# A change to a kernel

A Trainium2 kernel in raw Bass. Each change is traced through the code before it is run; then its result is given, and at the end why.

## The inputs

From the reference program:

~~~python
D_MODEL = 1024
BATCH = 1
SEQ = 256
DEPTH = 2
GRID_W = 64
CTX_LEN = 256
N_MOD = 9
D_FF = 2816
EPS = 1e-6
ROPE_BASE = 10000.0
RET_WIDTH = D_MODEL // 2
RET_HEADS = 4
RET_HEAD_DIM = RET_WIDTH // RET_HEADS
RET_CHUNK = 128
S5_WIDTH = D_MODEL - RET_WIDTH
S5_GROUP = 16
S5_GROUPS = S5_WIDTH // S5_GROUP
S5_STATE = 64
S5_DT_MIN = 0.001
S5_DT_MAX = 0.1
AB_IN_WIDTH = 4 * RET_WIDTH + S5_WIDTH
NA_HEADS = 16
NA_HEAD_DIM = D_MODEL // NA_HEADS
NA_KH_MAX = 8
NA_KW = 16
NA_QBLOCK_W = 16
NA_KSPAN_W = 2 * NA_KW
NEG_INF = -1e30
kernel_name = "hybrid_retention_s5_natten_macaron_dit"
~~~

The reference program's inputs, by name, type and shape:

~~~text
x: float32 [1, 256, 1024]
c: float32 [1, 1024]
ctx: float32 [1, 256, 1024]
c_ctx: float32 [1024]
w_mod: float32 [2, 1024, 9216]
b_mod: float32 [2, 9216]
norm_g: float32 [2, 3, 1024]
ffn_w1: float32 [2, 2, 1024, 5632]
ffn_w2: float32 [2, 2, 2816, 1024]
w_in_ab: float32 [1, 1024, 2560]
w_out_ab: float32 [1, 1024, 1024]
ret_decay_logit: float32 [1, 2, 4]
s5_lam_re: float32 [1, 2, 32, 64]
s5_lam_im: float32 [1, 2, 32, 64]
s5_log_dt: float32 [1, 2, 32]
s5_b_re: float32 [1, 2, 32, 64, 16]
s5_b_im: float32 [1, 2, 32, 64, 16]
s5_c_re: float32 [1, 2, 32, 16, 64]
s5_c_im: float32 [1, 2, 32, 16, 64]
s5_d: float32 [1, 512]
s5_glu_w: float32 [1, 512, 512]
s5_glu_b: float32 [1, 512]
na_w_qkv: float32 [1, 1024, 3072]
na_w_o: float32 [1, 1024, 1024]
na_rpb: float32 [1, 16, 15, 31]
final_g: float32 [1024]
~~~

## The kernel

This version passes the check below. Parts that the changes do not touch are left out, as marked.

~~~python
from contextlib import ExitStack
import numpy as np
import concourse.bass as bass
from concourse import mybir
F32 = mybir.dt.float32
F32R = mybir.dt.float32r
ALU = mybir.AluOpType
ACT = mybir.ActivationFunctionType
AX = mybir.AxisListType
P = 128
D = 1024
KT = D // P
NCTX = 256
NLAT = 256
T = NCTX + NLAT
HALVES = ((0, 0, NCTX), (1, NCTX, T))
FF = 2816
BLOCKS = (12, 10)
# ... lines 19 to 27 left out
SEGMENTS = (
# ... lines 29 to 33 left out
    + [(f"ffn3.{s}", n) for s, n in (("up0", 12), ("down0", 8), ("up1", 10), ("down1", 8))]
)
BASE, SIZE, ORDER = {}, {}, []
_n = 0
for _name, _count in SEGMENTS:
    BASE[_name], SIZE[_name] = _n, _count
    ORDER.append(_name)
    _n += _count
# ... lines 42 to 48 stand in the diff
    if _name in MOD_BESIDE:
        MOD_LOADS[_name] = tuple(_at)
        for _slot in range(MOD_BESIDE[_name][1]):
# ... lines 52 to 92 left out
def weight_tiles(x):
    tiles = np.zeros((TILES, P, 2048), np.float32)
# ... lines 95 to 103 left out
    w_in = column_tiles(x["w_in_ab"][0], 256)
# ... lines 105 to 109 left out
    for n, segment in enumerate(("na_q", "na_k", "na_v")):
# ... lines 111 to 114 left out
    out = {"tiles": weight_tiles(x)}
# ... lines 116 to 141 left out
    at = hd * RELH * RELW + (5 - p // GRID_W + r) * RELW - 48 + p % GRID_W + c
# ... lines 143 to 145 left out
def program(nc, i, out):
# ... lines 147 to 149 left out
    with ExitStack() as ctx:
        def sem(name):
            return ctx.enter_context(nc.semaphore(name))
        def sbuf(name, shape, dt=F32, scope=ctx):
            return scope.enter_context(nc.sbuf_tensor(name, shape, dt))
# ... lines 155 to 163 left out
        a_hi = sbuf("a_hi", [P, KT, T], F32R)
        a_lo = sbuf("a_lo", [P, KT, T], F32R)
        w_raw = sbuf("w_raw", [P, 2, 2048])
        w_hi = sbuf("w_hi", [P, 2, 2048], F32R)
        w_lo = sbuf("w_lo", [P, 2, 2048], F32R)
# ... lines 169 to 174 left out
        modv = sbuf("modv", [P, 2 * CHUNKS, 2])
        mod_acc = sbuf("mod_acc", [P, 2, 2, 2])
# ... lines 177 to 182 stand in the diff
        gate = sbuf("gate", [P, 2, KT])
        kint = sbuf("kint", [P, 32], mybir.dt.int32)
        sbuf("rows_gap", [P, 16])
        ps_all = ctx.enter_context(nc.psum_tensor("ps_all", [P, 4, 512], F32))
        ps = [ps_all[:, 2 * n:2 * n + 2] for n in range(2)]
        banks = ctx.enter_context(nc.psum_tensor("banks", [P, 4, 512], F32))
        bank = [banks[:, n] for n in range(4)]
        ps_sum = bank[3]
        glu_to = [[ps[0][:, 0, :], ps[0][:, 1, :]], [bank[2][:], bank[0][:]]]
        with ExitStack() as ffn:
            g_hi = sbuf("g_hi", [P, BLOCKS[0], T], F32R, ffn)
            g_lo = sbuf("g_lo", [P, BLOCKS[0], T], F32R, ffn)
            sil = sbuf("sil", [P, 2, T], F32, ffn)
            gated = sbuf("gated", [P, 2, T], F32, ffn)
# ... lines 197 to 202 stand in the diff
            cond_pad = sbuf("cond_pad", [P, KT, 32], F32, start)
        with ExitStack() as beside_up1:
# ... lines 205 to 208 left out
        with ExitStack() as end:
# ... lines 210 to 255 left out
        cond_ready = sem("cond_ready")
        w_in = [sem("w_in0"), sem("w_in1")]
        hi_ready, lo_ready, hi_half = sem("hi_ready"), sem("lo_ready"), sem("hi_half")
        pe_done = sem("pe_done")
        ps_free = [sem("ps_free0"), sem("ps_free1")]
# ... lines 261 to 267 left out
        sil_ready, g_split = sem("sil_ready"), sem("g_split")
# ... lines 269 to 275 left out
        g_hi_ready, normed_lat = sem("g_hi_ready"), sem("normed_lat")
        dve_chain = sem("dve_chain")
# ... lines 278 to 282 left out
        ret_sem = {n: sem("ret_" + n) for n in (
            "loads", "gam_in", "qk", "swapped", "by_cos", "rope", "gam", "exp1", "slope", "least", "cross", "exp2", "mask", "s", "p", "o",
            "osq", "kept", "gated", "sum", "std", "rstd", "spread", "mixed", "cast", "mix", "y_split", "ymix")}
        na_sem = {n: sem("na_" + n) for n in (
            "bias", "masked", "s", "added", "max", "exp", "recip", "scaled", "turned", "copied", "o",
            "hi", "mix")}
        out_stored = sem("out_stored")
        piece_in, piece_hi, piece_lo, piece_stored = sem("piece_in"), sem("piece_hi"), sem("piece_lo"), sem("piece_stored")
        parts_in = [sem("parts_in0"), sem("parts_in1")]
# ... lines 292 to 297 stand in the diff
        FFN_T0 = (0, 0, 0, NCTX)
        LAST_AT = slice(112, 112 + NLAT)
        FFN_AT = [slice(t0, T) for t0 in FFN_T0[:3]] + [LAST_AT]
        NORM_T0 = (0, 0, 0, 0, 0, NCTX, NCTX)
        AFTER_NORM = ("ffn0.up0", "s5_in", "ffn1.up0", "ffn2.up0", "na_k", "ffn3.up0")
        def split_halves(segment, n):
            return n - BASE["ffn3.up0"] - 1 if segment.startswith("ffn3") else None
        def width(segment):
            if "down" in segment:
                return BLOCKS[int(segment[-1])] * P
            return 4 * 256 if segment == "glu" else 2048
        def g_base(segment):
            return 22 * int(segment[3]) + (BLOCKS[0] if segment.endswith("1") else 0)
        def segment_of(n):
            for s in ORDER:
                if BASE[s] <= n < BASE[s] + SIZE[s]:
                    return s
            return None
# ... lines 316 to 320 left out
        PART_BASE = (0, 1, 3, 5, 7, 9, 10)
# ... lines 322 to 357 left out
        def early(value, n):
            return isinstance(value, int) and value < n
# ... lines 360 to 366 left out
        def piece_at(segment, it, slot):
            if segment == "ffn0.up0" and not early(it, 1) and not (isinstance(it, int) and it == 5):
                return 2 * it + slot - 2
            if segment == "ffn0.up1" and early(it, 2):
                return 2 * it + slot + 8
            return None
        piece_raw = scaled[:].rearrange("p s t -> p (s t)")
        piece_high = normed[:].rearrange("p s t -> p (s t)").bitcast(F32R)
# ... lines 375 to 380 stand in the diff
            return k - 2 if 2 <= k < 6 else None
        def turned_after(k):
# ... lines 383 to 385 left out
        def q_(name):
            return pt[:, STATE.index(name), :]
# ... lines 388 to 390 left out
        def mixer_loads(sp, segment, store_tables):
# ... lines 392 to 398 left out
            if segment == "ret_in":
                sp.wait_ge(pe_done, BASE["s5_in"])
# ... lines 401 to 405 left out
            if segment in BIAS_BESIDE:
                sp.wait_ge(pe_done, BASE["na_k"])
                n = 8 * BIAS_BESIDE.index(segment)
# ... lines 409 to 411 left out
        def _(sp):
            def fetch_mod(segment, it, slot):
                u = mod_at(segment, it, slot)
# ... lines 415 to 420 stand in the diff
            def fetch_weights(n, size, slot):
                if not early(n, 2):
                    sp.wait_ge(lo_ready, n - 1)
                src = i["tiles"][bass.ds(n, 1), :, 0:size].rearrange("a p c -> (a p) c")
                sp.dma_start(w_raw[:, slot, 0:size], src).then_inc(w_in[slot], 16)
# ... lines 426 to 435 left out
            def fetch_parts(j):
                sp.wait_ge(pe_done, BASE["ret_in"] + j - 1)
# ... lines 438 to 441 left out
            def retention_input():
                fetch_weights(BASE["ret_in"] + 1, 2048, 1)
                sp.wait_ge(piece_stored, 32 * PIECES)
                for j in range(2, 8):
                    fetch_parts(j)
                    if j <= 3:
                        sp.wait_ge(lo_ready, BASE["ret_in"] + j - 1)
                        sp.dma_start(w_raw[:, j - 2, 0:width("glu")], i["tiles"][BASE["glu"] + j - 2, :, 0:width("glu")]
                                     ).then_inc(w_in[j - 2], 16)
# ... lines 451 to 507 left out
            for segment in ORDER:
# ... lines 509 to 516 left out
                its = SIZE[segment] // 2
                body(segment, 0, its == 1)
                if segment == "ffn0.up0":
                    sp.wait_ge(mod_ready, FIRST_UNITS)
                if segment == "ffn0.down1":
# ... lines 522 to 528 stand in the diff
                    body(segment, 2, False)
                    body(segment, 3, False)
                    body(segment, 4, True)
                    continue
                if segment == "ffn0.down1":
# ... lines 534 to 556 left out
        def _(act):
            passed = [0]
            def split_hi(n, size, slot, count=1, half=None):
                act.wait_ge(w_in[slot], 8 * (n + 2 - slot) - passed[0])
                if not early(n, 2):
                    act.wait_ge(pe_done, n - 1)
                b = 0 if half is None else size // 2
                if half is not None:
                    nc.scalar.activation(w_hi[:, slot, 0:b], w_raw[:, slot, 0:b], ACT.Copy).then_inc(hi_half, 1)
                nc.scalar.activation(w_hi[:, slot, b:size], w_raw[:, slot, b:size], ACT.Copy).then_inc(hi_ready, count)
            def piece_to_high(p):
                if p is not None:
# ... lines 569 to 573 left out
                    nc.scalar.activation(piece_high, piece_raw, ACT.Copy).then_inc(piece_hi, 1)
            def angles(b):
                S = s5_sem
                if b == 0:
                    act.wait_ge(turn_ready, 1)
                    act.wait_ge(pe_done, BASE["ffn0.up1"])
# ... lines 580 to 587 left out
            def sines(b):
# ... lines 589 to 591 left out
                act.wait_ge(S["abs"], b + 1)
                nc.scalar.activation(early_sin[b % 2], early_sin[b % 2], ACT.Sin, scale=-TWO_PI)
                nc.scalar.activation(early_cos[b % 2], early_cos[b % 2], ACT.Sin, bias=half_pi[:, 0:1],
# ... lines 595 to 600 stand in the diff
                    act.wait_ge(pe_done, BASE[segment] + 2 * it + slot + 1)
                    nc.scalar.activation(sil[:, slot, t0:T], ps[slot][:, 0, t0:T], ACT.Silu).then_inc(sil_ready, 1)
                    act.wait_ge(ps_free[slot], BASE[segment] // 2 + it + 1)
                    g = g_hi[:, bass.ds(2 * it + slot, 1), FFN_AT[int(segment[3])]].rearrange("p a t -> p (a t)")
                    nc.scalar.activation(g, gated[:, slot, t0:T], ACT.Copy).then_inc(g_hi_ready, 1)
                def body(it, last):
                    for slot in range(2):
                        nxt = width(segment) if not (last and slot) else width(segment_of(BASE[segment] + SIZE[segment]))
# ... lines 609 to 617 left out
                if opens:
# ... lines 619 to 621 left out
                    if segment in ("ffn0.up0", "ffn1.up0"):
                        act.wait_ge(cond_in, 16 if segment == "ffn0.up0" else 32)
                        nc.scalar.activation(cond[:], cond[:], ACT.Silu).then_inc(cond_ready, 1)
                if segment == "ffn0.up0":
                    body(1, False)
                if segment == "ffn0.up1":
                    for it in range(SIZE[segment] // 2 - 1):
                        body(it, False)
                else:
# ... lines 631 to 636 stand in the diff
                if per == 1:
                    n = (BASE[last_h_tile(k_norm)] + k - slot) // 2
                else:
                    n = (BASE[last_h_tile(k_norm)] + k // 2) // 2
                act.wait_ge(ps_free[slot if per == 1 else (k // 2) % 2], n + 1)
                act.wait_ge(sq_summed, KT * k_norm + k - 1)
                nc.scalar.activation(sq[:, slot, t0:T], h[:, bass.ds(k, 1), t0:T].rearrange("p a t -> p (a t)"),
                                     ACT.Square).then_inc(sq_ready, 1)
            def down(segment):
                nxt = segment_of(BASE[segment] + SIZE[segment])
                k_norm = NORM_BESIDE.get(segment)
                tiles = SIZE[segment]
                def step(t, slot, first=False):
                    if segment == "ab_out" and t == 0:
# ... lines 651 to 658 stand in the diff
                        else:
                            for m in range(2):
                                square(k_norm, 2 * t - 2 + m, m)
                if segment == "ffn0.down0":
                    for t in range(tiles):
                        step(t, t % 2, t == 0)
                        if t % 2:
                            prepare(t // 2)
                elif segment == "ffn0.down1":
                    act.wait_ge(piece_stored, 32 * PIECES)
                    for t in range(tiles):
                        step(t, t % 2, t == 0)
                        if 1 <= t < 5:
# ... lines 672 to 677 stand in the diff
                    with act.Fori(1, tiles // 2 - 1) as it:
                        for slot in range(2):
                            step(2 * it + slot, slot)
                    step(tiles - 2, 0)
                    step(tiles - 1, 1)
                else:
                    for t in range(tiles):
                        step(t, t % 2, t == 0)
            def halved_norm(k_norm):
                n = BASE[AFTER_NORM[k_norm]]
                last = range(norm_first(k_norm), KT)
                def square_half(k, half):
# ... lines 690 to 693 left out
                    else:
                        act.wait_ge(ps_free[1], n // 2)
# ... lines 696 to 712 left out
                act.wait_ge(w_in[1], 8 * (n + 2) - passed[0])
# ... lines 714 to 817 left out
            def mixer0():
                S, R = s5_sem, ret_sem
                base = BASE["ret_in"]
# ... lines 821 to 1010 left out
        def _(dve):
            chain = [0]
            def link(ins):
                chain[0] += 1
                ins.then_inc(dve_chain, 1)
                dve.wait_ge(dve_chain, chain[0])
            def split_lo(n, size, slot, count=1, half=None):
                b = 0 if half is None else size // 2
                if half is not None:
                    dve.wait_ge(hi_half, half)
                    nc.vector.tensor_tensor(w_lo[:, slot, 0:b], w_raw[:, slot, 0:b],
                                            w_hi[:, slot, 0:b].bitcast(F32), ALU.subtract)
                dve.wait_ge(hi_ready, n + 1)
                nc.vector.tensor_tensor(w_lo[:, slot, b:size], w_raw[:, slot, b:size],
                                        w_hi[:, slot, b:size].bitcast(F32), ALU.subtract).then_inc(lo_ready, count)
            def piece_to_low(p):
                if p is not None:
# ... lines 1028 to 1030 left out
                    nc.vector.tensor_tensor(piece_low, piece_raw, piece_high.bitcast(F32), ALU.subtract).then_inc(piece_lo, 1)
            def mod_unit(u, raw, junk, acc, between=None):
# ... lines 1033 to 1043 left out
                nc.vector.tensor_tensor(modv[:, at, :], mod_acc[:, acc],
                                        bias_mod[:, at].rearrange("p (m a) -> p m a", a=1).broadcast_to([P, 2, 2]),
                                        ALU.add).then_inc(mod_ready, 1)
# ... lines 1047 to 1052 left out
                dve.wait_ge(mod_in[slot], 16 * (MOD_LOADS[segment][slot] + it + 1 - begin))
                mod_unit(u, mod_raw[:, slot], mod_junk, slot, between)
            def fraction(b):
# ... lines 1056 to 1062 stand in the diff
                    dve.wait_ge(sil_ready, g_base(segment) + 2 * it + slot + 1)
                    nc.vector.tensor_tensor(gated[:, slot, t0:T], sil[:, slot, t0:T], ps[slot][:, 1, t0:T],
                                            ALU.mult).then_inc(ps_free[slot], 1)
                def low(j, slot):
                    dve.wait_ge(g_hi_ready, g_base(segment) + j + 1)
                    hi, lo = [x[:, bass.ds(j, 1), FFN_AT[int(segment[3])]].rearrange("p a t -> p (a t)") for x in (g_hi, g_lo)]
                    nc.vector.tensor_tensor(lo, gated[:, slot, t0:T], hi.bitcast(F32), ALU.subtract).then_inc(g_split, 1)
                def body(it, last):
                    for slot in range(2):
                        nxt = width(segment) if not (last and slot) else width(segment_of(BASE[segment] + SIZE[segment]))
# ... lines 1073 to 1089 left out
                if segment in ("ffn0.up0", "ffn1.up0"):
                    dve.wait_ge(cond_ready, 2 if segment == "ffn0.up0" else 3)
# ... lines 1092 to 1101 left out
            def residual(n, slot, at, pair, t0, gated_by=gate):
                dve.wait_ge(pe_done, n + 1)
                for m in range(pair):
                    for half, b, e in halves(t0):
                        ins = nc.vector.scalar_tensor_tensor(
# ... lines 1107 to 1109 left out
                ins.then_inc(ps_free[slot], 1)
            def down(segment):
                f, b = int(segment[3]), int(segment[-1])
                if b == 0:
                    dve.wait_ge(mod_ready, (col(NORM_OF[f], 2) + KT) // 2)
                    for v in range(2):
                        ins = nc.vector.tensor_scalar(gate[:, v, :], modv[:, col(NORM_OF[f], 2):col(NORM_OF[f], 2) + KT, v],
                                                      0.5, None, ALU.mult)
                    link(ins)
                nxt = segment_of(BASE[segment] + SIZE[segment])
                def body(it, last):
                    for slot in range(2):
                        n = BASE[segment] + 2 * it + slot
# ... lines 1123 to 1131 stand in the diff
                            t = 2 * it + slot
                            if 2 <= t < 6:
                                finished(t - 2)
                            if 1 <= t < 5:
                                least(t - 1)
                            if t in (0, 1, 3, 5):
# ... lines 1138 to 1144 stand in the diff
                    with dve.Fori(0, SIZE[segment] // 2 - 1) as it:
                        body(it, False)
                body(SIZE[segment] // 2 - 1, True)
            def halved_norm(k_norm):
                n = BASE[AFTER_NORM[k_norm]]
                g = (k_norm // 3) * 24 + (k_norm % 3) * KT
                def residual_half(half):
                    b, e = HALVES[half][1:]
                    for k in range(norm_first(k_norm), KT):
                        ins = nc.vector.scalar_tensor_tensor(
                            h[:, k, b:e], closing_to(k_norm, k - norm_first(k_norm), half), gate[:, half, k:k + 1],
                            h[:, k, b:e], ALU.mult, ALU.add)
                    ins.then_inc(h_half if half == 0 else ps_free[1], 1)
                def root_mean_half(half):
# ... lines 1159 to 1163 left out
                    nc.vector.tensor_reduce(total[:, 2 * half:2 * half + 2], parts[:, 2 * half:2 * half + 2], AX.X,
                                            ALU.add).then_inc(total_ready, 1)
                    dve.wait_ge(std_ready, PART_BASE[k_norm] + half + 1)
                    nc.vector.reciprocal(rstd[:, 2 * half:2 * half + 2], std[:, 2 * half:2 * half + 2]).then_inc(rstd_ready, 1)
                def scale(k, half):
# ... lines 1169 to 1171 left out
                    nc.vector.scalar_tensor_tensor(ahead[k % 4][:, b:e], h[:, k, b:e], gain[:, half, k:k + 1],
                                                   bank[half][:, b:e], ALU.mult, ALU.mult).then_inc(scaled_ready, 1)
                def low(k, half):
                    b, e = HALVES[half][1:]
                    dve.wait_ge(a_hi_ready, made(k_norm, k, half))
                    nc.vector.scalar_tensor_tensor(a_lo[:, k, b:e], ahead[k % 4][:, b:e],
                                                   modv[:, col(k_norm, 0) + k, half:half + 1],
                                                   a_hi[:, k, b:e].bitcast(F32), ALU.add, ALU.subtract).then_inc(a_ready, 1)
# ... lines 1180 to 1182 left out
                for v in range(2):
                    ins = nc.vector.scalar_tensor_tensor(gain[:, v, :], modv[:, col(k_norm, 1):col(k_norm, 1) + KT, v], 1.0,
# ... lines 1185 to 1213 left out
            def norm(k_norm):
# ... lines 1215 to 1220 left out
                for v in range(2):
                    ins = nc.vector.scalar_tensor_tensor(gain[:, v, :], modv[:, col(k_norm, 1):col(k_norm, 1) + KT, v], 1.0,
# ... lines 1223 to 1226 left out
                def scale(k):
                    if k >= 4:
                        dve.wait_ge(a_ready, KT * PART_BASE[k_norm] + k - 3)
                    for half, b, e in halves(t0):
                        ins = nc.vector.scalar_tensor_tensor(ahead[k % 4][:, b:e], h[:, k, b:e], gain[:, half, k:k + 1],
# ... lines 1232 to 1323 left out
            def finished(hd):
# ... lines 1325 to 1329 left out
                for t in range(2):
                    at = d[:, 0, 384 * t:384 * t + P]
                    ins = nc.vector.tensor_tensor(at, at, const[:, C_IDENT:C_IDENT + P], ALU.add)
                ins.then_inc(R["mask"], 1)
            def prepare(tile):
                S = s5_sem
                mul, add, sub = ALU.mult, ALU.add, ALU.subtract
# ... lines 1337 to 1446 left out
            def mixer0():
                S, R = s5_sem, ret_sem
                mul, add, sub = ALU.mult, ALU.add, ALU.subtract
                base = BASE["ret_in"]
# ... lines 1451 to 1465 left out
                part = [prod[:, 256 * n:256 * n + 256] for n in range(4)]
                def w_products(b, n0, n1):
# ... lines 1468 to 1470 left out
                    for n in range(n0, n1):
                        x, z = BY_PART[n]
                        ins = nc.vector.tensor_tensor(
# ... lines 1474 to 1478 left out
                def w_combine(b, g):
# ... lines 1480 to 1485 left out
                    ins = nc.vector.tensor_tensor(wb[at, :, 0, :, 16 * g:16 * g + 16], o[0], o[1], sub)
                    if g == 1:
                        ins.then_inc(S["w"], 1)
                def c_products(b, n0, n1):
# ... lines 1490 to 1493 left out
                    for n in range(n0, n1):
                        x, z = BY_PART[n]
                        ins = nc.vector.tensor_tensor(
# ... lines 1497 to 1501 left out
                def c_combine(b, g):
# ... lines 1503 to 1507 left out
                    for ri, op in ((0, add), (1, sub)):
                        o = [part[2 * ri + n][at].rearrange("p (q n k) -> p q n k", q=2, n=8) for n in range(2)]
                        ins = nc.vector.tensor_tensor(cp[at, b % 2, :, ri, 1:9, 16 * g:16 * g + 16], o[0], o[1], op)
                    if g == 1:
                        ins.then_inc(S["c"], 1)
                def pair_of_states(pair):
                    b, slot = pair // 2, pair % 2
                    products, combine = (c_products, c_combine) if slot else (w_products, w_combine)
# ... lines 1516 to 1545 left out
                    for ri, op in ((0, sub), (1, add)):
                        ins = nc.vector.tensor_tensor(xs[:, slot, :, ri, 1:P + 1], back[:, 0, :, ri, :], back[:, 1, :, ri, :], op)
# ... lines 1548 to 1584 left out
                    nc.vector.tensor_tensor(heads[:, hd, :], heads[:, hd, :], gs[:, hd, :], mul).then_inc(R["gated"], 1)
# ... lines 1586 to 1599 left out
                for m in range(4):
                    ins = nc.vector.tensor_tensor(a_lo[:, 4 + m, :], y[:, m, :], a_hi[:, 4 + m, :].bitcast(F32), sub)
# ... lines 1602 to 1627 left out
            def pair_down(segment, k_norm, t0):
                nxt = segment_of(BASE[segment] + SIZE[segment])
# ... lines 1630 to 1642 left out
            def mixer1():
# ... lines 1644 to 1672 left out
                def low(tile):
                    dve.wait_ge(N["hi"], tile + 1)
                    nc.vector.tensor_tensor(
                        a_lo[:, tile, LAST_AT].rearrange("p (r c) -> p r c", c=GRID_W),
                        bank[tile % 2][:, 0:NLAT].rearrange("p (r c) -> p r c", c=GRID_W)[:, :, ::-1],
                        a_hi[:, tile, LAST_AT].bitcast(F32).rearrange("p (r c) -> p r c", c=GRID_W),
                        ALU.subtract).then_inc(N["mix"], 1)
# ... lines 1680 to 1712 left out
        def _(pool):
            def add_squares(k_norm):
                t0 = NORM_T0[k_norm]
                pool.wait_ge(sq_summed, KT * k_norm)
                for k in range(1, KT - 2):
# ... lines 1718 to 1720 left out
                    nc.gpsimd.tensor_tensor(sq_acc[:, t0:T], sq[:, 0, t0:T] if k == 1 else sq_acc[:, t0:T],
                                            sq[:, k % 2, t0:T], ALU.add).then_inc(sq_summed, 2 if k == 1 else 1)
            def mixer0():
# ... lines 1724 to 1728 left out
                pool.wait_ge(pe_done, BASE["s5_in"])
# ... lines 1730 to 1732 left out
                for b in range(8):
# ... lines 1734 to 1738 left out
                    for g in range(2):
                        at = slice(64 * g, 64 * g + 64)
                        ins = nc.gpsimd.tensor_tensor(wb[at, :, 1, :, 16 * g:16 * g + 16], o[0][at], o[1][at], ALU.add)
                    ins.then_inc(S["w_im"], 1)
                    pool.wait_ge(S["w_im"], b + 1)
                    if b < 4:
                        for n in (2 * b, 2 * b + 1):
                            pool.wait_ge(ret_sem["swapped"], n + 1)
                            nc.gpsimd.tensor_tensor(qk[:, n, NCTX:T], qk[:, n, NCTX:T], const[:, C_COS:C_COS + NLAT],
# ... lines 1748 to 1753 stand in the diff
            for f in range(4):
                if f == 1:
                    mixer0()
                if f == 3:
# ... lines 1758 to 1763 stand in the diff
            def turn(dst, src, n=P):
                return pe.transpose(dst, src, const[0:n, C_IDENT:C_IDENT + n])
            def three(dst, w, x, start, stop_, before_lo=None):
                pe.matmul(dst, w[1], x[0], start=start, stop=False)
                pe.matmul(dst, w[0], x[0], start=False, stop=False)
# ... lines 1769 to 1775 stand in the diff
                        pe.wait_ge(lo_ready, BASE[segment] + 2 * it + slot + 1)
                        pe.wait_ge(ps_free[slot], BASE[segment] // 2 + it)
                        w = [x[:, slot].rearrange("p (k h f) -> p k h f", k=KT, h=2) for x in (w_hi, w_lo)]
                        for k in range(KT):
                            for m in range(2):
                                mm = three(ps[slot][:, m, t0:T], [x[:, k, m] for x in w],
                                           (a_hi[:, k, FFN_AT[int(segment[3])]], a_lo[:, k, FFN_AT[int(segment[3])]]),
                                           k == 0, k == KT - 1)
                        mm.then_inc(pe_done, 1)
# ... lines 1785 to 1791 left out
            def down(segment):
                f, b = int(segment[3]), int(segment[-1])
                t0, K = FFN_T0[f], BLOCKS[b]
                g_end = g_base(segment) + K
                def tile(it, slot):
                    pe.wait_ge(lo_ready, BASE[segment] + 2 * it + slot + 1)
                    pe.wait_ge(ps_free[slot], BASE[segment] // 2 + it)
# ... lines 1799 to 1805 stand in the diff
                    mm.then_inc(pe_done, 1)
                its = SIZE[segment] // 2
                with pe.Fori(0, its - 1 if closing(segment) else its) as it:
# ... lines 1809 to 1815 left out
            def close(k_norm, K, pair, weights, rows):
                n = BASE[AFTER_NORM[k_norm]] - 1
                first = norm_first(k_norm)
                def part(ks, half):
# ... lines 1820 to 1824 left out
                pe.wait_ge(lo_ready, n + 1)
                pe.wait_ge(ps_free[1], n // 2)
                part(range(K), 0).then_inc(half_done, 1)
# ... lines 1828 to 1859 left out
            def halved_opening(k_norm):
                n = BASE[AFTER_NORM[k_norm]]
                def unit(slot, k, b, e, half):
# ... lines 1863 to 1865 left out
                    for m in range(2):
                        lo = (lambda: pe.wait_ge(a_ready, made(k_norm, k, half))) if slot == 0 and m == 0 else None
# ... lines 1868 to 1972 left out
            def opening(k_norm):
# ... lines 1974 to 1977 left out
                for slot, k in order:
# ... lines 1979 to 1985 left out
                    for m in range(2):
                        lo = (lambda: pe.wait_ge(a_ready, KT * PART_BASE[k_norm] + k + 1)) if slot == 0 and m == 0 else None
# ... lines 1988 to 2314 left out
~~~

## The check

Each version is built for the chip and then run in the instruction-level simulator with its race detector on. The run must end, and the outputs must be finite and agree with the reference within bounds. A version can fail by a data race, a semaphore race, a deadlock, NaN or inf, wrong values, a read of memory that it has not written, or a refusal by the build. The simulator fills memory that was never written with NaN and refuses most reads of bytes that still belong to an earlier tile.

## Change 1, to the kernel above

~~~diff
--- before.py
+++ after.py
@@ -42,7 +42,10 @@
 TILES = _n
 MOD_BESIDE = {"ffn0.up0": (8, 2, 1, 5), "ffn0.down0": (18, 1, 0, 4), "ffn0.up1": (22, 2, 0, 5),
               "ffn1.up0": (32, 2, 1, 5), "ffn1.down0": (42, 1, 0, 4), "ffn1.up1": (46, 2, 0, 5),
-              "ffn2.up0": (56, 2, 1, 5), "ffn2.down0": (66, 1, 0, 4), "ffn2.up1": (70, 2, 0, 1)}
+              "ffn1.down1": (56, 1, 0, 2), "ffn2.up0": (58, 2, 1, 5), "ffn2.down1": (68, 1, 0, 4)}
+SEVEN = ("ffn2.up1",)
+BEFORE_SEVEN = ("ffn2.down0",)
+AFTER_SEVEN = ("ffn2.down1",)
 MOD_LOADS = {}
 _at = [0, 0]
 for _name in ORDER:
@@ -177,6 +180,8 @@
         gain = sbuf("gain", [P, 2, KT])
         sq = sbuf("sq", [P, 2, T])
         sq_acc = sbuf("sq_acc", [P, T])
+        with ExitStack() as beside_stat:
+            last_token_lo = sbuf("last_token_lo", [P, 4, NCTX], F32R, beside_stat)
         stat = sbuf("stat", [P, 2 * 2 * 2 * (P + 1)])
         scaled = sbuf("scaled", [P, 2, T])
         normed = sbuf("normed", [P, 2, T])
@@ -197,6 +202,8 @@
             with ExitStack() as mod:
                 mod_raw = sbuf("mod_raw", [P, 2, 2, D], F32, mod)
                 mod_junk = sbuf("mod_junk", [P, 2, D], mybir.dt.bfloat16, mod)
+            with ExitStack() as seven:
+                token_sums = sbuf("token_sums", [P, 5, 4, NCTX], F32R, seven)
         with ExitStack() as start:
             start_w = sbuf("start_w", [P, KT, KT, 2 * P], F32, start)
             start_row = sbuf("start_row", [P, 2, 2 * P], F32, start)
@@ -292,6 +299,15 @@
         mask_kept = [sem(f"mask_kept{n}") for n in range(4)]
         mask_in = [sem(f"mask_in{n}") for n in range(4)]
         turn_ready = sem("turn_ready")
+        op_hi, OP_HI_AT = start_even, KT // 2
+        op_lo, OP_LO_AT = start_product, KT
+        op_sum, OP_SUM_AT = start_gain, KT
+        op_done, OP_DONE_AT = start_turned, KT
+        token_raw, TOKEN_RAW_AT = start_copied, KT
+        token_hi, TOKEN_HI_AT = start_hi, 4
+        token_lo, TOKEN_LO_AT = start_lo, 5
+        op_gated, OP_GATED_AT = normed_lat, KT
+        op_copied, OP_COPIED_AT = cond_ready, 3
         table_kept = [sem("table_kept0"), sem("table_kept1")]
         table_in = [sem("table_in0"), sem("table_in1")]
         NORM_OF = (0, 2, 3, 5)
@@ -375,6 +391,36 @@
         piece_low = sq[:].rearrange("p s t -> p (s t)").bitcast(F32R)
         score_bank = [banks[:, 2:4, :], ps_all[:, 0:2, :]]
         PAIRS = UNITS // 2
+        REGION = (0, 1, 3, 2, 4, 7, 6)
+        SUM_OF = {2: 0, 3: 1, 4: 2, 6: 3}
+        w_sums = [scaled[:, 0], scaled[:, 1], normed[:, 0], normed[:, 1]]
+        outs = sq[:].rearrange("p s t -> p (s t)")
+        below, above = slice(0, 4), slice(4, 8)
+        ctx_at, lat_at = slice(0, NCTX), slice(NCTX, T)
+        rows_of = [(a_hi[:, below, ctx_at], a_lo[:, below, ctx_at]), (a_hi[:, above, ctx_at], a_lo[:, above, ctx_at]),
+                   (token_sums[:, 0], token_sums[:, 1]), (token_sums[:, 2], token_sums[:, 3]), (token_sums[:, 4], last_token_lo[:]),
+                   (a_hi[:, below, lat_at], a_lo[:, below, lat_at]), (a_hi[:, above, lat_at], a_lo[:, above, lat_at])]
+        TOKEN_SUMS = (2, 3, 4, 5)
+        def ring(w, j, i):
+            r = (7 * j + i + 1) % 8
+            return w[:].rearrange("p s c -> p (s c)")[:, 512 * r:512 * r + 512].rearrange("p (k f) -> p k f", k=4)
+        def block_of(slot, output, part):
+            return w_raw[:, slot].rearrange("p (a k h f) -> p a k h f", a=2, k=4, h=2)[:, part, :, output]
+        def operand(j, i):
+            if i in SUM_OF:
+                return w_sums[SUM_OF[i]].rearrange("p (k f) -> p k f", k=4)
+            return block_of(j % 2, *{0: (0, 0), 1: (0, 1), 5: (1, 1)}[i])
+        def products(slot):
+            return (ps_all if slot == 0 else banks)[:].rearrange("p a t -> p (a t)")
+        def region(slot, r, n=1):
+            return products(slot)[:, 256 * r:256 * (r + n)]
+        def wait_product(engine, segment, j, i):
+            if i == 6:
+                engine.wait_ge(pe_done, BASE[segment] + j + 1)
+            else:
+                engine.wait_ge(op_done, OP_DONE_AT + 60 * SEVEN.index(segment) + 6 * j + i + 1)
+        def raw_tokens(x):
+            return x[:].rearrange("p s t -> p (s t)").rearrange("p (k t) -> p k t", k=4)
         def pair_of(j):
             return j // 2, j % 2, 2 * (j % 2)
         def beside_first(k):
@@ -415,6 +461,8 @@
                 if u is None:
                     return
                 per, begin = MOD_BESIDE[segment][1:3]
+                if segment in AFTER_SEVEN and early(it, 1):
+                    sp.wait_ge(pe_done, BASE[segment])
                 sp.wait_ge(mod_ready, u if per == 1 or early(it, begin + 1) else u - 1)
                 src = i["w_mod"][bass.ds(u, 1)].rearrange("a p c -> (a p) c")
                 sp.dma_start(mod_raw[:, slot].rearrange("p a c -> p (a c)"), src).then_inc(mod_in[slot], 16)
@@ -522,7 +570,7 @@
                     sp.wait_ge(mod_ready, 32)
                     sp.dma_start(b_raw[:].rearrange("p n c k -> p (n c k)"), i["s5_b"]).then_inc(s5_sem["loads"], 16)
                     sp.dma_start(c_in[:].rearrange("p n c k -> p (n c k)"), i["s5_c"]).then_inc(s5_sem["loads"], 16)
-                peeled = segment in ("ffn0.up0", "ffn0.up1")
+                peeled = segment in ("ffn0.up0", "ffn0.up1", "ffn1.down1")
                 if peeled:
                     body(segment, 1, False)
                 if segment == "ffn0.up1":
@@ -595,6 +643,9 @@
                                      scale=-TWO_PI).then_inc(S["tables"], 1)
                 nc.scalar.activation(warm[:], eps[:], ACT.Silu)
             def up(segment):
+                if segment in SEVEN:
+                    seven_up(segment)
+                    return
                 t0 = FFN_T0[int(segment[3])]
                 opens = segment in AFTER_NORM
                 def finish(it, slot):
@@ -631,6 +682,57 @@
                     with act.Fori(2 if segment == "ffn0.up0" else 1 if opens else 0, SIZE[segment] // 2 - 1) as it:
                         body(it, False)
                 body(SIZE[segment] // 2 - 1, True)
+            def operand_hi(segment, j, i):
+                n = BASE[segment] + j
+                if i in SUM_OF:
+                    act.wait_ge(op_sum, OP_SUM_AT + 40 * SEVEN.index(segment) + 4 * j + SUM_OF[i] + 1)
+                elif i == 0:
+                    act.wait_ge(w_in[j % 2], 8 * (n + 2 - j % 2) - passed[0])
+                if 7 * j + i >= 8:
+                    wait_product(act, segment, *divmod(7 * j + i - 8, 7))
+                else:
+                    act.wait_ge(pe_done, BASE[segment] - (1 if (i + 1) % 8 < 4 and j == 0 or i == 0 else 0))
+                nc.scalar.activation(ring(w_hi, j, i), operand(j, i), ACT.Copy).then_inc(hi_ready if i == 6 else op_hi, 1)
+            def seven_up(segment):
+                for i in range(3, 7):
+                    operand_hi(segment, 0, i)
+                tiles = SIZE[segment]
+                def silu(j):
+                    act.wait_ge(ps_free[j % 2], (BASE[segment] + j) // 2 + 1)
+                    nc.scalar.activation(sil[:, j % 2, :], outs[:, 0:T], ACT.Silu).then_inc(sil_ready, 1)
+                def first_product(j):
+                    wait_product(act, segment, j, 1)
+                    if j >= 2:
+                        act.wait_ge(g_split, g_base(segment) + j - 1)
+                    nc.scalar.activation(gated[:, j % 2, 256:512], region(j % 2, 0), ACT.Copy).then_inc(op_copied, 1)
+                def gated_hi(j):
+                    act.wait_ge(op_gated, OP_GATED_AT + tiles * SEVEN.index(segment) + j + 1)
+                    nc.scalar.activation(g_hi[:, j, :], gated[:, j % 2, :], ACT.Copy).then_inc(g_hi_ready, 1)
+                for j in range(tiles):
+                    if j < tiles - 1:
+                        operand_hi(segment, j + 1, 0)
+                    if j:
+                        silu(j - 1)
+                    if j < tiles - 1:
+                        operand_hi(segment, j + 1, 1)
+                        operand_hi(segment, j + 1, 2)
+                    first_product(j)
+                    if j:
+                        gated_hi(j - 1)
+                    if j < tiles - 1:
+                        for i in range(3, 7):
+                            operand_hi(segment, j + 1, i)
+                    else:
+                        wait_product(act, segment, j, 2)
+                        split_hi(BASE[segment] + tiles, width(segment_of(BASE[segment] + tiles)), 0)
+                silu(tiles - 1)
+                gated_hi(tiles - 1)
+            def token_high(segment, t):
+                if segment in BEFORE_SEVEN and t in (2, 4, 5, 7):
+                    n = (2, 4, 5, 7).index(t)
+                    act.wait_ge(token_raw, TOKEN_RAW_AT + 4 * BEFORE_SEVEN.index(segment) + n + 1)
+                    nc.scalar.activation(rows_of[TOKEN_SUMS[n]][0], raw_tokens((sq, sil, gated, sil)[n]),
+                                         ACT.Copy).then_inc(token_hi, 1)
             def square(k_norm, k, slot):
                 t0 = NORM_T0[k_norm]
                 per = 1 if "down" in last_h_tile(k_norm) else 2
@@ -651,8 +753,12 @@
                         pass
                     elif not (isinstance(t, int) and t == tiles - 1):
                         split_hi(BASE[segment] + t + 1, width(segment), 1 - slot, half=split_halves(segment, BASE[segment] + t + 1))
+                    elif nxt in SEVEN:
+                        for i in range(3):
+                            operand_hi(nxt, 0, i)
                     elif nxt:
                         split_hi(BASE[segment] + t + 1, width(nxt), 0, half=split_halves(segment, BASE[segment] + t + 1))
+                    token_high(segment, t)
                     if k_norm and not first:
                         if "down" in segment:
                             square(k_norm, t - 1, 1 - slot)
@@ -672,6 +778,9 @@
                             exponentials(t - 1)
                         if t < 4:
                             slopes(t)
+                elif segment in BEFORE_SEVEN:
+                    for t in range(tiles):
+                        step(t, t % 2, t == 0)
                 elif "down" in segment:
                     step(0, 0, True)
                     step(1, 1)
@@ -1056,7 +1165,106 @@
                 dve.wait_ge(s5_sem["magic"], b + 1)
                 nc.vector.scalar_tensor_tensor(early_sin[b % 2], early_cos[b % 2], MAGIC, early_sin[b % 2], ALU.subtract,
                                                ALU.subtract).then_inc(s5_sem["frac"], 1)
+            def operand_lo(segment, j, i):
+                if i == 6:
+                    dve.wait_ge(hi_ready, BASE[segment] + j + 1)
+                else:
+                    dve.wait_ge(op_hi, OP_HI_AT + 60 * SEVEN.index(segment) + 6 * j + i + 1)
+                nc.vector.tensor_tensor(ring(w_lo, j, i), operand(j, i), ring(w_hi, j, i).bitcast(F32),
+                                        ALU.subtract).then_inc(lo_ready if i == 6 else op_lo, 1)
+            def seven_up(segment):
+                for i in range(3, 7):
+                    operand_lo(segment, 0, i)
+                tiles = SIZE[segment]
+                def two(x):
+                    return x.rearrange("p (a t) -> p a t", a=2)
+                def early_sums(j):
+                    slot = j % 2
+                    u2 = gated[:, slot, 0:256]
+                    p1 = gated[:, slot, 256:512]
+                    dve.wait_ge(op_copied, OP_COPIED_AT + tiles * SEVEN.index(segment) + j + 1)
+                    wait_product(dve, segment, j, 4)
+                    nc.vector.tensor_tensor(u2, p1, region(slot, 4), ALU.add).then_inc(dve_chain, 1)
+                    chain[0] += 1
+                    nc.vector.tensor_tensor(outs[:, 0:256], p1, region(slot, 1), ALU.add)
+                    dve.wait_ge(dve_chain, chain[0])
+                    link(nc.vector.tensor_tensor(two(outs[:, 256:768]), two(region(slot, 2, 2)),
+                                                 u2.rearrange("p (a t) -> p a t", a=1).broadcast_to([P, 2, 256]), ALU.add))
+                    link(nc.vector.tensor_tensor(outs[:, 768:1024], outs[:, 512:768], region(slot, 2), ALU.add))
+                def last_sums(j):
+                    slot = j % 2
+                    wait_product(dve, segment, j, 6)
+                    nc.vector.tensor_tensor(outs[:, 256:768], outs[:, 256:768], region(slot, 6, 2),
+                                            ALU.add).then_inc(ps_free[slot], 1)
+                def gating(j):
+                    dve.wait_ge(sil_ready, g_base(segment) + j + 1)
+                    nc.vector.tensor_tensor(gated[:, j % 2, :], sil[:, j % 2, :], outs[:, T:2 * T], ALU.mult).then_inc(op_gated, 1)
+                def low(j):
+                    dve.wait_ge(g_hi_ready, g_base(segment) + j + 1)
+                    nc.vector.tensor_tensor(g_lo[:, j, :], gated[:, j % 2, :], g_hi[:, j, :].bitcast(F32),
+                                            ALU.subtract).then_inc(g_split, 1)
+                for j in range(tiles):
+                    if j:
+                        last_sums(j - 1)
+                    if j < tiles - 1:
+                        operand_lo(segment, j + 1, 0)
+                    if j:
+                        gating(j - 1)
+                    if j < tiles - 1:
+                        operand_lo(segment, j + 1, 1)
+                        operand_lo(segment, j + 1, 2)
+                    if j:
+                        low(j - 1)
+                    if j < tiles - 1:
+                        operand_lo(segment, j + 1, 3)
+                        operand_lo(segment, j + 1, 4)
+                    early_sums(j)
+                    if j < tiles - 1:
+                        operand_lo(segment, j + 1, 5)
+                        operand_lo(segment, j + 1, 6)
+                    else:
+                        split_lo(BASE[segment] + tiles, width(segment_of(BASE[segment] + tiles)), 0)
+                last_sums(tiles - 1)
+                gating(tiles - 1)
+                low(tiles - 1)
+            def token_parts(segment, t):
+                b11, b21, b22 = rows_of[0], rows_of[1], rows_of[6]
+                b12 = (a_hi[:, below, lat_at], a_lo[:, below, lat_at])
+                base = 4 * BEFORE_SEVEN.index(segment)
+                t3, t1, t2, other = raw_tokens(sq), raw_tokens(sil), raw_tokens(gated), raw_tokens(gated)
+                def combined(o, a, b, op):
+                    return nc.vector.tensor_tensor(o, a, b, op)
+                def token_low(n, raw):
+                    dve.wait_ge(token_hi, TOKEN_HI_AT + base + n + 1)
+                    hi, lo = rows_of[TOKEN_SUMS[n]]
+                    nc.vector.tensor_tensor(lo, raw, hi.bitcast(F32), ALU.subtract).then_inc(token_lo, 1)
+                if t == 0:
+                    combined(t3, b22[0].bitcast(F32), b12[0].bitcast(F32), ALU.subtract)
+                    link(combined(other, b22[1].bitcast(F32), b12[1].bitcast(F32), ALU.subtract))
+                if t == 1:
+                    combined(t3, t3, other, ALU.add).then_inc(token_raw, 1)
+                if t == 2:
+                    token_low(0, t3)
+                    combined(t1, b12[0].bitcast(F32), b11[0].bitcast(F32), ALU.subtract)
+                    link(combined(other, b12[1].bitcast(F32), b11[1].bitcast(F32), ALU.subtract))
+                if t == 3:
+                    combined(t1, t1, other, ALU.add).then_inc(token_raw, 1)
+                    dve.wait_ge(token_raw, TOKEN_RAW_AT + base + 2)
+                    link(combined(t2, b22[0].bitcast(F32), t1, ALU.subtract))
+                if t == 4:
+                    token_low(1, t1)
+                    combined(t2, t2, b22[1].bitcast(F32), ALU.add).then_inc(token_raw, 1)
+                if t == 5:
+                    token_low(2, t2)
+                    link(combined(t1, b21[0].bitcast(F32), t2, ALU.subtract))
+                if t == 6:
+                    combined(t1, t1, b21[1].bitcast(F32), ALU.add).then_inc(token_raw, 1)
+                if t == 7:
+                    token_low(3, t1)
             def up(segment):
+                if segment in SEVEN:
+                    seven_up(segment)
+                    return
                 t0 = FFN_T0[int(segment[3])]
                 opens = segment in AFTER_NORM
                 def gating(it, slot):
@@ -1123,9 +1331,14 @@
                         def between():
                             if not (last and slot):
                                 split_lo(n + 1, width(segment), 1 - slot, half=split_halves(segment, n + 1))
+                            elif nxt in SEVEN:
+                                for i in range(3):
+                                    operand_lo(nxt, 0, i)
                             elif nxt:
                                 split_lo(n + 1, width(nxt), 1 - slot, half=split_halves(segment, n + 1))
                         mod_beside(segment, it, slot, between)
+                        if segment in BEFORE_SEVEN:
+                            token_parts(segment, 2 * it + slot)
                         if segment == "ffn0.down0" and slot:
                             prepare(it)
                         if segment == "ffn0.down1":
@@ -1138,7 +1351,7 @@
                                 prepare({0: 4, 1: 5, 3: 6, 5: 7}[t])
                         if not (last and slot and closing(segment)):
                             residual(n, slot, 2 * it + slot, 1, FFN_T0[f])
-                if segment in ("ffn0.down0", "ffn0.down1"):
+                if segment in ("ffn0.down0", "ffn0.down1", "ffn1.down1") + BEFORE_SEVEN:
                     for it in range(SIZE[segment] // 2 - 1):
                         body(it, False)
                 else:
@@ -1748,6 +1961,24 @@
                                                     ALU.mult).then_inc(ret_sem["by_cos"], 1)
             def mixer1():
                 add_squares(4)
+            def weight_sums(segment):
+                at = SEVEN.index(segment)
+                for j in range(SIZE[segment]):
+                    n, slot = BASE[segment] + j, j % 2
+                    pool.wait_ge(w_in[slot], 8 * (n + 2 - slot) - 48)
+                    a11, a12, a21, a22 = [block_of(slot, o, a) for o in range(2) for a in range(2)]
+                    s3, s1, s2, s4 = [w_sums[x].rearrange("p (k f) -> p k f", k=4) for x in range(4)]
+                    for x, (o, a, b, op) in enumerate(((s3, a11, a21, ALU.subtract), (s1, a21, a22, ALU.add),
+                                                       (s2, s1, a11, ALU.subtract), (s4, a12, s2, ALU.subtract))):
+                        if j == 0 and x == 0:
+                            pool.wait_ge(pe_done, BASE[segment] - 2)
+                        if j and x < 3:
+                            pool.wait_ge(op_lo, OP_LO_AT + 60 * at + 6 * (j - 1) + x + 3)
+                        elif j:
+                            pool.wait_ge(lo_ready, n)
+                        if x >= 2:
+                            pool.wait_ge(op_sum, OP_SUM_AT + 40 * at + 4 * j + x)
+                        nc.gpsimd.tensor_tensor(o, a, b, op).then_inc(op_sum, 1)
             nc.gpsimd.memset(cond_pad[:].rearrange("p k c -> p (k c)"), 0.0).then_inc(set_done, 1)
             nc.gpsimd.memset(half_pi[:], float(np.pi / 2)).then_inc(set_done, 1)
             nc.gpsimd.memset(magic[:], MAGIC).then_inc(set_done, 1)
@@ -1758,6 +1989,8 @@
                     mixer1()
                 if f:
                     add_squares(NORM_OF[f])
+                if f"ffn{f}.up1" in SEVEN:
+                    weight_sums(f"ffn{f}.up1")
             add_squares(6)
         @block.tensor
         def _(pe):
@@ -1769,7 +2002,29 @@
                 if before_lo:
                     before_lo()
                 return pe.matmul(dst, w[0], x[1], start=False, stop=stop_)
+            def seven_up(segment):
+                at = SEVEN.index(segment)
+                for j in range(SIZE[segment]):
+                    n, slot = BASE[segment] + j, j % 2
+                    pe.wait_ge(ps_free[slot], n // 2)
+                    for i in range(7):
+                        if j == 0 and i == 4:
+                            pe.wait_ge(ps_free[1], n // 2)
+                        if j == 0 and i in TOKEN_SUMS:
+                            pe.wait_ge(token_lo, TOKEN_LO_AT + 4 * at + i - 1)
+                        if i == 6:
+                            pe.wait_ge(lo_ready, n + 1)
+                        else:
+                            pe.wait_ge(op_lo, OP_LO_AT + 60 * at + 6 * j + i + 1)
+                        hi, lo = ring(w_hi, j, i), ring(w_lo, j, i)
+                        for k in range(4):
+                            mm = three(region(slot, REGION[i]), (hi[:, k], lo[:, k]), [x[:, k] for x in rows_of[i]],
+                                       k == 0, k == 3)
+                        mm.then_inc(pe_done if i == 6 else op_done, 1)
             def up(segment):
+                if segment in SEVEN:
+                    seven_up(segment)
+                    return
                 t0 = FFN_T0[int(segment[3])]
                 def body(it):
                     for slot in range(2):
@@ -1799,7 +2054,9 @@
                     pe.wait_ge(g_split, g_end - 2)
                     w = [x[:, slot, 0:K * P].rearrange("p (k f) -> p k f", k=K) for x in (w_hi, w_lo)]
                     for k in range(K):
-                        if k == K - 2:
+                        if k == K - 2 and segment in AFTER_SEVEN:
+                            pe.wait_ge(g_split, g_end - 1)
+                        elif k == (K - 1 if segment in AFTER_SEVEN else K - 2):
                             pe.wait_ge(g_split, g_end)
                         mm = three(ps[slot][:, 0, t0:T], [x[:, k] for x in w],
                                    (g_hi[:, k, FFN_AT[f]], g_lo[:, k, FFN_AT[f]]), k == 0, k == K - 1)
~~~

### Trace

1. The diff, in order.
 - MOD_BESIDE: two units go to ffn1.down1, ffn2.up0 starts at 58, four units go to ffn2.down1. ffn2.down0 and ffn2.up1 lose theirs.
 - last_token_lo is laid under stat; token_sums is laid over mod_raw and mod_junk.
 - Old start semaphores get new names with offsets.
 - Helpers: 8-slot ring over w_hi/w_lo, w_sums in scaled/normed, outs in sq, products over all four banks of ps_all or banks.
 - SP: a pe_done wait before mod loads in AFTER_SEVEN; ffn1.down1 is peeled.
 - ACT: operand_hi, seven_up, token_high. DVE: operand_lo, seven_up, token_parts, unrolled loops. Pool: weight_sums. PE: seven_up, finer g_split waits.

2. Space and aliasing. token_sums is 5*4*256*4 = 20480 bytes; mod_raw 16384 plus mod_junk 4096 is 20480, so nothing grows. last_token_lo is 4096 bytes under stat's 8*129*4 = 4128. No printed line uses stat in ffn2.

3. Modulation units. The fourth field is a count: 8+10=18, 18+4=22. New: 56+2=58, 58+10=68, 68+4=72, the old total. Does u=58 overwrite slot 0 while unit 57 is read? With a register it, the wait is only mod_ready>=57, which does not cover unit 57. However SP's weight fetches for ffn2.up0 waited `lo_ready, n - 1` on splits that DVE issues after unit 57, so the overwrite is ordered. In ffn2.down1 `sp.wait_ge(pe_done, BASE[segment])` keeps token_sums until every product is done. mod_at is left out; whether it gives None for a register it=2 in ffn1.down1 is not visible. The old (70,2,0,1) needed the same for register trips.

4. Algebra. s3=a11-a21, s1=a21+a22, s2=s1-a11, s4=a12-s2; t3=b22-b12, t1=b12-b11, t2=b22-t1, last=b21-t2. Products 0..6 are a11b11, a12b21, s3t3, s1t1, s2t2, a22(b21-t2), s4b22, in regions 0,1,3,2,4,7,6. outs[0:256]=p0+p1=c11. u2=p0+p4; outs[256:512]=u2+p3, outs[512:768]=u2+p2, outs[768:]=that+p3=c22. Adding regions 6 and 7 gives c12=u2+p3+s4b22 and c21=u2+p2+a22(b21-t2). The Winograd identities hold, the negated last token sum matching the plus sign.

5. Token buffers. t=0 links both differences; t=1 adds them into sq, token_raw 1. ACT t=2 waits offset+1, writes token_sums 0; DVE waits token_hi and writes the low part. t=2/3 build t1 in sil through gated; the wait on token_raw 2 precedes overwriting gated with t2. t=4 completes t2; t=5 takes its low part and starts the last sum in sil, after token_low(1) waited for ACT's read. t=6 raises token_raw 4. At t=7 rows_of[5], b12 itself, is overwritten: b12 is last read at t=2, and no product uses it. PE waits token_lo i-1 = 1..4 for i=2..5.

6. Does ACT block DVE at t=7? ACT does operand_hi 0..2, then token_high; DVE does operand_lo 0..2, then token_low(3). ACT's i=2 needs op_sum 1, for which Pool needs w_in and pe_done BASE-2. No cycle.

7. Pool's constant 48 against passed: retention_input replaces six ret_in tiles, j=2..7, by parts, three per slot, 3*16=48. It agrees.

8. Ring. m=7j+i, slot (m+1)%8. m=0..2 use 1..3 and wait pe_done BASE-1 (down0's slot 0 tile finished); m=3..6 use 4..7 and wait BASE; m=7 uses 0. m=8 waits product 0. Tile 9 (m=63..69) uses 0..6. The following split covers 1280 elements, slots 0,1 and half of 2, and waits product (9,2). The next split waits pe_done BASE+10, all of tile 9. DVE's low write waits op_hi/hi_ready and inherits both.

9. Pool reuse. Tile j's s3, s1, s2 wait op_lo 6(j-1)+3,4,5, exactly products 2,3,4 of tile j-1; s4 waits lo_ready n, product 6. s2 and s4 wait op_sum for Pool's own preceding output. The next DMA into w_raw waits lo_ready, behind op_sum 4 via ACT, so behind Pool's reads. Operands are SBUF, legal for GpSimd.

10. PSUM. Tile 0 uses ps_all; region 4 lies in ps[1], hence `pe.wait_ge(ps_free[1], n // 2)` at i=4. Does product 1's start spoil product 0 in bank 0? The Trainium skill's PSUM page says first_mm clears bits, not data; product 0 is finished, so it keeps its values. ACT reads region 0 after product 1; DVE reads bank 0 only after op_copied; bank 1 is done by product 3, bank 2 by 4, bank 3 by 6. No access meets a PE write in one bank. Each DVE add has one PSUM input. Reuse by j+2 waits ps_free from last_sums(j).

11. outs and gated. early_sums(j) overwrites outs[0:256] after gating(j-1), which waited sil_ready, so ACT's read is over. u2 is waited on through dve_chain before its read, and outs[512:768] is linked. ACT's p1 write into gated waits g_split for j-2; for j<2, token_raw 4 covers the token readers.

12. Trip j=4. ACT (5,0) waits (3,6); silu(3) needs last_sums(3), DVE's first action; (5,1),(5,2) wait (4,0),(4,1), whose low parts exist from the previous trip; first_product, then gated_hi(3) behind gating(3), which needs silu(3) and stands behind the low part of (5,0). DVE low(3), then 3,4; early_sums(4) needs (4,4); ACT 5,6 need (4,4),(4,5). Closed without a cycle. At j=9 PE finishes without down1's split.

13. down1. Tile 9's g_split is last: K=10, so k=8 waits g_end-1 and k=9 waits g_end. ACT's square overwrites sq after gated_hi(9), behind gating(9). This closes.

14. Reused semaphores: cond_ready 3 matches `2 if segment == "ffn0.up0" else 3`. The other end values (KT, KT//2, 4, 5) and any later wait on normed_lat are left out.

15. Nothing printed fails. The riskiest access is the overwrite of live w_hi ring slots, closed by `wait_product(act, segment, *divmod(7 * j + i - 8, 7))` and, at the end, `wait_product(act, segment, j, 2)`. The remaining risk lies in the unseen semaphore offsets and mod_at. The forecast is a pass.

Verdict before the run: it passes the check (chance of passing: 80 in 100).

### Result

The version passed the check. It also gave the right result on a Trainium2 chip.

## Why change 1 passed

A near version failed with a data race:

~~~text
PsumBankConflict: PSUM bank conflict (core 0): DVE READ(ps_all) and the earlier PE WRITE(ps_all) both use PSUM bank 2, partitions 0-31, and nothing orders them: the earlier instruction is PE instruction #5719 and engine DVE is only synchronized with PE instructions through #5700.
Prior Instruction I-10750 :  PE Matmult out=[dt.float32@ps_all_set+1280:[[2048, 128], [1, 256]]] in=[dt.float32r@a_hi_set+3328:[[4096, 128], [1, 256]], dt.float32r@w_lo_set+3840:[[4096, 128], [1, 128]]] start_tensor_calc=False stop_tensor_calc=False tile_size=(128, 128) tile_position=(0, 0) 
[cut]
~~~

From that version to this one:

~~~diff
--- before.py
+++ after.py
@@ -392,5 +392,5 @@
         score_bank = [banks[:, 2:4, :], ps_all[:, 0:2, :]]
         PAIRS = UNITS // 2
-        REGION = (0, 1, 3, 2, 4, 6, 5)
+        REGION = (0, 1, 3, 2, 4, 7, 6)
         SUM_OF = {2: 0, 3: 1, 4: 2, 6: 3}
         w_sums = [scaled[:, 0], scaled[:, 1], normed[:, 0], normed[:, 1]]
@@ -702,5 +702,5 @@
                     nc.scalar.activation(sil[:, j % 2, :], outs[:, 0:T], ACT.Silu).then_inc(sil_ready, 1)
                 def first_product(j):
-                    wait_product(act, segment, j, 0)
+                    wait_product(act, segment, j, 1)
                     if j >= 2:
                         act.wait_ge(g_split, g_base(segment) + j - 1)
@@ -1195,5 +1195,5 @@
                     slot = j % 2
                     wait_product(dve, segment, j, 6)
-                    nc.vector.tensor_tensor(outs[:, 256:768], outs[:, 256:768], region(slot, 5, 2),
+                    nc.vector.tensor_tensor(outs[:, 256:768], outs[:, 256:768], region(slot, 6, 2),
                                             ALU.add).then_inc(ps_free[slot], 1)
                 def gating(j):
~~~

The place most easily broken is a PSUM bank shared by a finished product and one still running. A region is 256 fp32, so a 512-fp32 bank holds regions 2b and 2b+1. `early_sums` reads region 4 (bank 2) after only `wait_product(dve, segment, j, 4)`, while PE runs products 5 and 6.

`REGION = (0, 1, 3, 2, 4, 7, 6)` puts those two in bank 3, and `last_sums` reads them after product 6. The near version's `(0, 1, 3, 2, 4, 6, 5)` put product 6 in region 5, bank 2. Its message matches: `ps_all_set+1280` is 5*256, and `a_hi_set+3328` is 6*512+256, row block 6 of the latent half, `rows_of[6]` at k=2. The DVE read is likely that of region 4. #5700 to #5719 is 19, which fits product 5's 12 matmuls plus the seventh of product 6.

The deciding rule is in the message and in the Trainium skill's PSUM page: two engines may not use one bank and quadrant at once, even at different addresses.

The `first_product` hunk guards bank 0. For j below 9, `operand_hi(segment, j + 1, 2)` already waits for product (j, 1); only the last tile needs the changed wait. That failure: not run.

The trace in hindsight. Step 10 decided it: "bank 1 is done by product 3, bank 2 by 4, bank 3 by 6" is the property the near version lacked. Step 15 named the ring overwrite as riskiest, though step 10 had closed the bank hazard that the near version met. Steps 3, 7 and 14 rested partly on left-out lines: `mod_at`, the value of `passed[0]`, and the end values of the reused semaphores. For these inputs the pass settles those doubts in the simulator, and the stated correct chip run supports the result there.

To carry over. When several matmul results share PSUM banks and another engine reads some early, map each result to its bank and check that no product still to run writes a bank being read. Check the last trip separately, where waits given by the next tile's work are missing.
